# A change to a kernel

A Trainium2 kernel in raw Bass. Each change is traced through the code before it is run; then its result is given, and at the end why.

## The inputs

From the reference program:

~~~python
D_MODEL = 2048
BATCH = 1
SEQ = 256
DEPTH = 1
DEC_BATCH = 8
DEC_SEQ = 8
PAST_LEN = 256
PAGE_SIZE = 128
MIX_WIDTH = D_MODEL
ATTN_WIDTH = MIX_WIDTH // 2
POOL_WIDTH = MIX_WIDTH - ATTN_WIDTH
N_HEADS = 8
HEAD_DIM = ATTN_WIDTH // (2 * N_HEADS)
V_DIM = 2 * HEAD_DIM
ROT_DIM = HEAD_DIM // 4
ROPE_THETA = 500000.0
POOL_WINDOWS = (2, 4, 8, 16)
N_POOL_GROUPS = len(POOL_WINDOWS)
POOL_GROUP_WIDTH = POOL_WIDTH // N_POOL_GROUPS
POOL_HIST = max(POOL_WINDOWS) - 1
IN_WIDTH = 3 * ATTN_WIDTH + POOL_WIDTH
D_FF = 4 * D_MODEL
N_MOD = 6
Q_BLOCK = 128
EPS = 1e-6
kernel_name = "hymba_diffattn_pool_decoder_step"
_drawn_inputs = setup_inputs
def setup_inputs(seed: int = 0) -> dict:
    key = jax.random.key(seed)
    ks = jax.random.split(key, 28)
    n_pages = PAST_LEN // PAGE_SIZE
    n_used = DEC_BATCH * n_pages
    n_phys = (n_used * 5) // 4
    def nrm(k, shape, s):
        return jax.random.normal(k, shape, jnp.float32) * s
    def gain(k, shape):
        return 1.0 + 0.05 * jax.random.normal(k, shape, jnp.float32)
    page_table = jax.random.permutation(ks[7], n_phys)[:n_used].reshape(DEC_BATCH, n_pages).astype(jnp.int32)
    return {
        "x_prompt": nrm(ks[0], (BATCH, SEQ, D_MODEL), 1.0),
        "x_sample": nrm(ks[1], (DEC_BATCH, DEC_SEQ, D_MODEL), 1.0),
        "cache_k": nrm(ks[2], (DEPTH, n_phys, PAGE_SIZE, N_HEADS, 2 * HEAD_DIM), 1.0),
        "cache_v": nrm(ks[3], (DEPTH, n_phys, PAGE_SIZE, N_HEADS, V_DIM), 1.0),
        "state_pool": nrm(ks[4], (DEPTH, DEC_BATCH, POOL_HIST, POOL_WIDTH), 1.0),
        "page_table": page_table,
        "c_prompt": nrm(ks[5], (BATCH, D_MODEL), 1.0),
        "c_sample": nrm(ks[6], (DEC_BATCH, D_MODEL), 1.0),
        "w_ada": nrm(ks[8], (DEPTH, D_MODEL, N_MOD * D_MODEL), 0.5 * D_MODEL ** -0.5),
        "b_ada": nrm(ks[9], (DEPTH, N_MOD * D_MODEL), 0.01),
        "g_pre_mix": gain(ks[10], (DEPTH, D_MODEL)),
        "w_in": nrm(ks[11], (DEPTH, D_MODEL, IN_WIDTH), D_MODEL ** -0.5),
        "lambda_q1": nrm(ks[12], (DEPTH, HEAD_DIM), 0.1),
        "lambda_k1": nrm(ks[13], (DEPTH, HEAD_DIM), 0.1),
        "lambda_q2": nrm(ks[14], (DEPTH, HEAD_DIM), 0.1),
        "lambda_k2": nrm(ks[15], (DEPTH, HEAD_DIM), 0.1),
        "g_subln": gain(ks[16], (DEPTH, V_DIM)),
        "w_pool": nrm(ks[17], (DEPTH, N_POOL_GROUPS, POOL_GROUP_WIDTH, POOL_GROUP_WIDTH), POOL_GROUP_WIDTH ** -0.5),
        "pool_scale": gain(ks[18], (DEPTH, POOL_WIDTH)),
        "w_out": nrm(ks[19], (DEPTH, MIX_WIDTH, D_MODEL), MIX_WIDTH ** -0.5),
        "g_post_mix": gain(ks[20], (DEPTH, D_MODEL)),
        "g_pre_ffn": gain(ks[21], (DEPTH, D_MODEL)),
        "w_ff1": nrm(ks[22], (DEPTH, D_MODEL, D_FF), D_MODEL ** -0.5),
        "w_ff2": nrm(ks[23], (DEPTH, D_FF, D_MODEL), D_FF ** -0.5),
        "g_post_ffn": gain(ks[24], (DEPTH, D_MODEL)),
    }
def setup_inputs(seed=0):
    import zlib
    import numpy as np
    out = dict(_drawn_inputs(seed))
    spreads = {}
    factors = {'b_ada': 3.722,
     'lambda_q1': 4.184,
     'lambda_q2': 189.112,
     'lambda_k2': 3.123,
     'g_subln': 5.7,
     'pool_scale': 5.326,
     'g_post_mix': 3.906,
     'g_pre_ffn': 3.647,
     'g_post_ffn': 4.078}
    for name, (base, spread) in spreads.items():
        noise = np.random.default_rng([zlib.crc32(name.encode()), seed]).standard_normal(out[name].shape)
        drawn = base * np.exp(spread * noise) if base else spread * noise
        out[name] = __import__('jax').numpy.asarray(drawn.astype(out[name].dtype))
    for name, factor in factors.items():
        out[name] = (out[name] * factor).astype(out[name].dtype)
    return out
~~~

## The kernel

This version passes the check below. Parts that the changes do not touch are left out, as marked.

~~~python
import concourse.bass as bass
from concourse import mybir
import numpy as np
P = 128
D = 2048
KT = D // P
NP_, NS = 256, 64
T = NP_ + NS
SEQS, STEPS = 8, 8
NSEQ = 1 + SEQS
HEADS, HD = 8, 64
PAST, PAGE, PAGES = 256, 128, 2
# ... lines 13 to 17 left out
SCALE = HD ** -0.5
EPS = 1e-6
# ... lines 20 to 28 stand in the diff
TOKENS = [0, 128, 192]
PARTED = 12
PAIRS = KT // 2
UNITS = [(0, 1), (1, 2)] + [(2 * g, 2 * g + 2) for g in range(1, PAIRS)]
Q_C4 = QUARTERS
# ... lines 34 to 40 stand in the diff
C_ID, C_DIAG = 0, 128
C_NEWMASK, C_M0, C_M1 = 256, 512, 513
C_FIX, C_END = 514, 578
G_PRE_MIX, G_POST_MIX, G_PRE_FFN, G_POST_FFN, G_POOL, G_SUB, G_END = 0, 16, 32, 48, 64, 72, 73
class Steps:
    def __init__(self, eng, sem):
        self.eng, self.sem, self.base, self.n = eng, sem, 0, 0
    def mark(self, instruction):
        instruction.then_inc(self.sem, 1)
        self.n += 1
    def wait(self):
        self.eng.wait_ge(self.sem, self.base + self.n)
    def then(self, instruction):
        self.mark(instruction)
        self.wait()
    def enter(self, i, per):
        self.start, self.per = self.base + self.n, per
        self.base, self.n = self.start + i * per, 0
    def leave(self, turns):
        assert self.n == self.per, self.n
        self.base, self.n = self.start + turns * self.per, 0
def decoder_step(nc, stream, x_cm, c_cm, kc, vc, table_pg, state_cm, w_pool, bias, gains, lam4, trig, consts,
# ... lines 63 to 65 left out
    ds = bass.ds
# ... lines 67 to 78 left out
    w_hi = [own(f"w_hi{q}", [P, 1024], f32r) for q in range(4)]
    w_lo = [own(f"w_lo{q}", [P, 1024], f32r) for q in range(4)]
    R_H = region(2 * KT * T * 4)
    h_hi, h_lo = at("h_hi", [P, KT, T], f32r, R_H), at("h_lo", [P, KT, T], f32r, R_H + KT * T * 4)
    pool_w = at("pool_w", [P, POOL_GROUPS, 2, 256], f32, R_H)
    x_scaled, m_scaled = at("x_scaled", [P, KT, T], f32, R_H), at("m_scaled", [P, KT, T], f32, R_H + KT * T * 4)
    R_C = region(2 * KT * T * 4)
    m_hi, m_lo = at("m_hi", [P, KT, T], f32r, R_C), at("m_lo", [P, KT, T], f32r, R_C + KT * T * 4)
    v_cm = at("v_cm", [P, HEADS, T], f32, R_C)
# ... lines 88 to 90 left out
    squares = at("squares", [P, KT, T], f32, R_C)
    normed = at("normed", [P, KT, T], f32, R_C + KT * T * 4)
# ... lines 93 to 103 left out
    q_cm, k_cm = back[:, 0:HEADS, :], back[:, HEADS:KT, :]
# ... lines 105 to 109 left out
    R_S = region(5120)
# ... lines 111 to 117 left out
    pair = [at(f"pair{n}", [P, 2, T], f32, R_S + n * 2 * T * 4) for n in range(2)]
    relu = [at(f"relu{n}", [P, T], f32, R_S + n * T * 4) for n in range(2)]
    relu2 = [at(f"relu2{n}", [P, T], f32, R_S + (2 + n) * T * 4) for n in range(2)]
    R_T = region(3 * T * 4)
    cos_sin = at("cos_sin", [P, 2, T], f32, R_T)
    rstd = at("rstd", [P, T], f32, R_T + 2 * T * 4)
# ... lines 124 to 126 left out
    mod = own("mod", [P, 24, 4, NSEQ])
    gate = own("gate", [P, KT, NSEQ])
    scale2 = own("scale2", [P, KT, NSEQ])
    tab = own("tab", [P, C_END])
    gain = own("gain", [P, G_END])
# ... lines 132 to 150 left out
    QUARTER_BANKS = [bank[0], bank[1], bank[3], bank[7]]
# ... lines 152 to 155 left out
    def S(name):
        return nc.alloc_semaphore(name)
    raw_loaded = [[S(f"raw_loaded{s}_{h}") for h in range(2)] for s in range(4)]
    slot_used = [S(f"slot_used{s}") for s in range(4)]
    half_free = S("half_free")
# ... lines 161 to 167 stand in the diff
    parts_summed, parts_copied = S("parts_summed"), S("parts_copied")
    squared, meaned, rooted, normed_s, rstd_s = S("squared"), S("meaned"), S("rooted"), S("normed_s"), S("rstd_s")
    ada_copied, sel_done, mod_done = S("ada_copied"), S("sel_done"), S("mod_done")
    part_turned, part_done = S("part_turned"), S("part_done")
    gate_done, mod_sum = S("gate_done"), S("mod_sum")
    prompt_mod, sample_mod, h_hi_s, h_ready = S("prompt_mod"), S("sample_mod"), S("h_hi_s"), S("h_ready")
# ... lines 174 to 201 left out
    def use_of(use, off):
        return off % 4, use + off // 4
# ... lines 204 to 228 stand in the diff
        k = ap9.shape[1]
        return ap9[:, :, 1:NSEQ].unsqueeze(2).to_broadcast([P, k, STEPS, SEQS])
    def mod_of(first_block):
        return mod[:, first_block:first_block + 4, :, :].rearrange("p b t s -> p (b t) s")
    GATE1, SCALE2, SHIFT2, GATE2 = 8, 12, 16, 20
    def wait_piece(eng, n):
        who = PIECES[n][0]
        eng.wait_ge(x_dve if who == "dve" else x_pool, sum(1 for p in PIECES[:n + 1] if p[0] == who))
# ... lines 237 to 240 left out
    def out_next(t, j):
        if j < 3:
            return OUT_C4 + t, out_use(t), SUPER[j + 1], j + 1
        return (OUT_C4 + t + 1, out_use(t + 1), SUPER[0], 0) if t + 1 < OUT_GROUPS else first_chunk(0)
    block = nc.Block()
# ... lines 246 to 251 stand in the diff
                for h in range(2):
                    half = slice(h * 1024, (h + 1) * 1024)
                    sp.dma_start(raw[s][:, half], stream[ds(4 * i + s, 1), :, half].rearrange("a p n -> p (a n)")).then_inc(
                        raw_loaded[s][h], 16)
        for n, (_, first, end) in enumerate(PIECES):
            wait_piece(sp, n)
            sp.dma_start(y_out[:, first:end, :], x[:, first:end, :]).then_inc(y_stored, 16)
        sp.wait_ge(y_stored, 16 * len(PIECES))
    @block.scalar
    def _(act):
# ... lines 262 to 278 stand in the diff
        def root(src, need_mean, width):
            act.wait_ge(meaned, need_mean)
            act.activation(rstd[:, :], src, ACT.Sqrt, bias=eps, scale=1.0 / width).then_inc(rooted, 1)
        def ada_copy(nb, use, off):
            slot, u = use_of(use, off)
            act.wait_ge(slot_used[slot], 2 * u + 4)
            act.wait_ge(sel_done, nb + 1)
            act.activation(ada_rows[:, :], ADA[:, :], ACT.Copy).then_inc(ada_copied, 1)
        def hi_half(c4, use, off, j, h):
            slot, u = use_of(use, off)
            act.wait_ge(raw_loaded[slot][h], 16 * (u + 1))
            act.wait_ge(half_free, 8 * c4 + (2 * j + h + 1))
            act.activation(w_hi[2 * (j % 2) + h][:, :], raw[slot][:, h * 1024:(h + 1) * 1024], ACT.Copy).then_inc(
                hi_ready, 1)
        def block4(c4, use, offs, following, evac, t):
            for j in range(4):
                if j < 3:
                    nxt = (c4, use, offs[j + 1], j + 1)
                else:
                    nxt = following
                if nxt is not None:
                    for h in range(2):
                        hi_half(*nxt, h)
                wait_chunk(act, c4, j)
# ... lines 303 to 334 stand in the diff
            done = fill_ada(f)[1]
            if done is not None and done < PARTED:
                ada_copy(done, fill(f)[1], fill(f)[2] - 1)
        def evac_fill(f):
            c4, _, _, j = fill(f)
# ... lines 340 to 452 left out
        def evac_out(c4, j, t):
            n = 4 * t + j
            act.wait_ge(sq_summed, n + 1)
            act.activation(out_sq[j % 2][:, :], bank[j % 2][:, 0:T], ACT.Square).then_inc(out_squared, 1)
            act.wait_ge(sample_gated, n + 1)
            freed(act.activation(back[:, n, 0:NP_], bank[j % 2][:, 0:NP_], ACT.Copy, scale=gate[:, n, 0:1]), j)
            act.wait_ge(bank_free[j % 2], 2 * c4 + (BANK_LEAD + j // 2 + 2))
            act.wait_ge(gated_summed, n)
            act.activation(gated_sq[:, :], back[:, n, :], ACT.Square).then_inc(gated_squared, 1)
        def ffn_first(g):
# ... lines 463 to 469 stand in the diff
                for h in range(2):
                    hi_half(*out_next(t, j), h)
# ... lines 472 to 480 left out
        act.activation(root_t, SQ_SUMS, ACT.Sqrt, bias=eps, scale=1.0 / KT).then_inc(rooted, 1)
        scale_m(KT - 1)
        act.wait_ge(total_done, 1)
        act.activation(root_t, total_t, ACT.Sqrt, bias=eps, scale=1.0 / KT).then_inc(rooted, 1)
        shift = mod_of(SHIFT2)
# ... lines 486 to 531 left out
        def mlp_group(g, following, first=False, last=False):
# ... lines 533 to 550 left out
        mlp_group(0, ffn_first(1), first=True)
# ... lines 552 to 555 left out
        act.activation(root_t, LAST_SUMS, ACT.Sqrt, bias=eps, scale=1.0 / KT).then_inc(rooted, 1)
# ... lines 557 to 559 left out
    def _(dve):
        mine = Steps(dve, dstep)
# ... lines 562 to 582 left out
        mine.mark(dve.tensor_scalar(gain[:, G_SUB:G_SUB + 1], gain[:, G_SUB:G_SUB + 1], 1.0 - LAM_INIT, None, ALU.mult))
        def invert_root(turn):
# ... lines 585 to 593 stand in the diff
            dve.tensor_reduce(out, MODT[:, :].rearrange("p (t k s) -> p t s k", t=4, k=4)[:, :, 0:NSEQ, :], AX.X,
                              ALU.add).then_inc(mod_sum, 1)
            dve.wait_ge(mod_sum, nb + 1)
            dve.tensor_tensor(out, out,
                              ada_bias[:, ds(nb, 1), :].rearrange("p a t -> p (a t)").unsqueeze(2).to_broadcast(
                                  [P, 4, NSEQ]), ALU.add).then_inc(mod_done, 1)
        def mod_part(p, use, off):
            slot, u = use_of(use, off)
# ... lines 602 to 607 left out
        def lo_half(c4, use, off, j, h):
            slot, u = use_of(use, off)
            dve.wait_ge(hi_ready, 8 * c4 + (2 * j + h + 1))
            q = 2 * (j % 2) + h
            dve.tensor_tensor(w_lo[q][:, :], raw[slot][:, h * 1024:(h + 1) * 1024], w_hi[q][:, :],
                              ALU.subtract).then_inc(slot_used[slot], 1)
        def block4(c4, use, offs, following, evac, t):
            for j in range(4):
                nxt = (c4, use, offs[j + 1], j + 1) if j < 3 else following
                if nxt is not None:
                    for h in range(2):
                        lo_half(*nxt, h)
# ... lines 620 to 702 stand in the diff
                dve.wait_ge(roped, turn)
            mine.mark(dve.tensor_tensor(rope[2][:, :], src, cos_sin[:, 0, :], ALU.mult))
            mine.mark(dve.stream_shuffle(rope[1][:, :], src, swap))
            mine.wait()
            mine.then(dve.tensor_tensor(rope[3][:, :], rope[1][:, :], cos_sin[:, 1, :], ALU.mult))
            dve.tensor_tensor(dst, rope[2][:, :], rope[3][:, :], ALU.add).then_inc(roped, 1)
# ... lines 709 to 715 stand in the diff
        def rotate_q(f):
            if f < 8:
                wait_evac(fill(f)[0], fill(f)[3])
# ... lines 719 to 849 left out
        attn_lo(slice(4, 8), slice(0, NP_), 2)
# ... lines 851 to 863 stand in the diff
                dve.tensor_tensor(total[:, :], total[:, :], part, ALU.add).then_inc(done, 1)
# ... lines 865 to 922 left out
        shift = mod_of(SHIFT2)
# ... lines 924 to 935 left out
        def pair_gated(g):
            tiles = slice(2 * g, 2 * g + 2)
# ... lines 938 to 943 left out
        def pair_added(g):
            tiles = slice(2 * g, 2 * g + 2)
            dve.wait_ge(pair_mixed, 2 * g + 1)
            dve.tensor_tensor(mixed[:, :, :], x_scaled[:, tiles, :], mixed[:, :, :], ALU.add).then_inc(pair_mixed, 1)
        def unit_scaled(n):
            first, end = UNITS[n]
            count, at_ = end - first, first % 2
            dve.wait_ge(pair_mixed, first + 1 if n < 2 else first + 2)
# ... lines 952 to 958 stand in the diff
            part = seq_view(pair[n % 2][:, 0:count, NP_:T])
            dve.tensor_tensor(part, part, bcast_seq(shift[:, first:end, :]), ALU.add).then_inc(unit_shifted, 1)
        def unit_lo(n):
            first, end = UNITS[n]
# ... lines 963 to 965 left out
            dve.tensor_tensor(h_lo[:, first:end, :], u[:, 0:end - first, :], h_hi[:, first:end, :], ALU.subtract).then_inc(
# ... lines 967 to 1021 left out
        def mlp_group(g, following, first=False, last=False):
# ... lines 1023 to 1050 left out
                evac = evac_ff2_first
            if last:
# ... lines 1053 to 1059 stand in the diff
            block4(c4 + 7, use + 8, PLAIN, following, evac, 3)
        mlp_group(0, ffn_first(1), first=True)
# ... lines 1062 to 1068 left out
        for name, first, end in PIECES:
            if name == "dve":
                parts = PARTS[:, 0:end - first, :]
                mine.then(dve.tensor_tensor(parts, back[:, first:end, :], wide(RSTD3, end - first), ALU.mult))
                dve.tensor_tensor(x[:, first:end, :], x[:, first:end, :], parts, ALU.add).then_inc(x_dve, 1)
# ... lines 1074 to 1076 left out
    def _(pool):
        mine = Steps(pool, pstep)
        pool.dma_start(pages_sb[:, :], table_pg).then_inc(pg_loaded, 16)
        mine.then(pool.memset(k_cm, 0.0))
# ... lines 1081 to 1105 stand in the diff
        pool.wait_ge(v_stored, 16)
        pool.wait_ge(vt_evac, 6)
        def load_pages(cache, dst, b, sems):
            for pg in range(PAGES):
                n = b * PAGES + pg
                page = pool.value_load(pages_sb[0:1, n:n + 1], min_val=0, max_val=cache.shape[0] - 1)
                pool.dma_start(dst[:, b % 2, pg, :], cache[ds(page, 1), :, :].rearrange("a p n -> p (a n)")).then_inc(
# ... lines 1113 to 1166 left out
                    load_pages(vc, v_pages, b, v_loaded)
        pool_tile(7)
# ... lines 1169 to 1175 stand in the diff
            pool.tensor_tensor(seq_view(x_scaled[:, tiles, NP_:T]), seq_view(x[:, tiles, NP_:T]), bcast_seq(scale2[:, tiles, :]),
                               ALU.mult).then_inc(x_scaled_s, 1)
        for n in range(KT):
            tiles = slice(n, n + 1)
# ... lines 1180 to 1184 left out
        for name, first, end in PIECES:
# ... lines 1186 to 1190 left out
    def _(pe):
        def sum_parts(turn):
            pieces = [(4 * g, 4 * g + 4) for g in range(4)]
            n = 0
            for piece, (first, end) in enumerate(pieces):
                pe.wait_ge(squared, 4 * turn + piece + 1)
                for k in range(first, end):
                    rows = slice(n % 4 * 32, n % 4 * 32 + 32)
                    last = pe.matmul(bank[5][rows, 0:T], ones[:, 0:32], squares[:, k, :], start=(n < 4), stop=(n >= KT - 4))
                    n += 1
            last.then_inc(parts_summed, 1)
        def mean_of_parts(turn):
            pe.wait_ge(parts_copied, turn + 1)
            pe.matmul(bank[5][:, 0:T], ones[:, :], rstd[:, :], start=True, stop=True).then_inc(meaned, 1)
        def ada_chunk(nb, use, off, a):
            slot, u = use_of(use, off)
            if a == 0:
                pe.wait_ge(ada_copied, nb + 1)
            for kk in range(4):
                if kk % 2 == 0:
                    pe.wait_ge(raw_loaded[slot][kk // 2], 16 * (u + 1))
                last = pe.matmul(ADA[32 * kk:32 * kk + NSEQ, :], silu_c[:, 4 * a + kk, :],
                                 raw[slot][:, kk * 512:(kk + 1) * 512], start=(a == 0), stop=(a == 3))
            last.then_inc(slot_used[slot], 2)
# ... lines 1215 to 1228 left out
        def ada_turn(nb):
            pe.wait_ge(ada_copied, nb + 2)
            pe.wait_ge(mod_done, nb + 1)
            for t in range(4):
                last = pe.transpose(MODT[:, t * P:(t + 1) * P], ada_rows[:, t * P:(t + 1) * P], ident)
            last.then_inc(sel_done, 1)
# ... lines 1235 to 1247 left out
        def super_tile(c4, use, p, k, j, xh, xl, ready, between=None):
# ... lines 1249 to 1256 left out
        def plain4(c4, use, xh, xl, ready, between=None):
# ... lines 1258 to 1261 left out
                        between()
        pe.wait_ge(ones_set, 1)
# ... lines 1264 to 1311 stand in the diff
                    ada_chunk(nb, use, place, a)
                else:
                    k = 4 * (nb - PARTED) + a
                    ada_part_chunk(0, use, place, k, k == 0)
# ... lines 1316 to 1325 stand in the diff
                ada_turn(done)
# ... lines 1327 to 1333 stand in the diff
                pe.wait_ge(vt_evac, t - 1)
            rows = P if tile < 2 else NS
# ... lines 1336 to 1339 left out
        def scores(h):
# ... lines 1341 to 1345 left out
            for qt in range(2):
                for m in range(2):
                    rows = slice(m * HD, (m + 1) * HD)
# ... lines 1349 to 1505 left out
        def first_product(c, k, i):
            c4, _, _, j = first_chunk(c)
# ... lines 1508 to 1515 left out
        for i in range(2):
            pe.wait_ge(bank_free[i], 2 * FFN_C4 + (BANK_LEAD + 1))
        for c in range(4):
            c4, use, off, j = first_chunk(c)
            slot, u = use_of(use, off)
            for h in range(2):
                pe.wait_ge(slot_used[slot], 2 * u + (3 + h))
# ... lines 1523 to 1529 stand in the diff
                for k, i in order:
# ... lines 1531 to 1541 left out
        def hidden_wait(g):
            def wait(h, part):
                pe.wait_ge(hidden, 16 * g + (2 + 8 * h + 4 * part + 4))
# ... lines 1545 to 1550 left out
        def mlp_group(g, first=False, last=False):
# ... lines 1552 to 1564 left out
        mlp_group(0, first=True)
# ... lines 1566 to 1573 left out
def shape_tables():
    tab = np.zeros((P, C_END), np.float32)
    rows = np.arange(P)
# ... lines 1577 to 1593 left out
    for p in range(P):
        d = p % HD
        if d < rot:
            ang = (pos * inv[d % (rot // 2)]).astype(np.float32)
# ... lines 1598 to 1618 stand in the diff
        out = []
        for n in range(len(products) + len(ada)):
            out.append(products[places.index(n)] if n in places else ada.pop(0))
# ... lines 1622 to 1634 stand in the diff
        up = [chunk(w_ff1, 16 * g + n) for n in range(16)]
        if g == 0:
            up[:4] = [quarter_chunk(w_ff1, c, range(4)) for c in range(4)]
        places, blocks = [(FIRST, (20, 21)), (SUPER, (22,)), (SUPER, (23,)), (PLAIN, ())][g]
# ... lines 1639 to 1643 left out
def kernel(**inputs):
# ... lines 1645 to 1650 left out
    arrays = {
# ... lines 1652 to 1656 left out
        "table_pg": a["page_table"].reshape(1, SEQS * PAGES),
        "state_cm": np.ascontiguousarray(a["state_pool"][0].reshape(SEQS, HIST, 8, P).transpose(3, 2, 1, 0)).reshape(
# ... lines 1659 to 1665 stand in the diff
        "trig": trig,
        "consts": tab,
# ... lines 1668 to 1675 left out
    def rows(cm):
# ... lines 1677 to 1685 left out
~~~

## The check

Each version is built for the chip and then run in the instruction-level simulator with its race detector on. The run must end, and the outputs must be finite and agree with the reference within bounds. A version can fail by a data race, a semaphore race, a deadlock, NaN or inf, wrong values, a read of memory that it has not written, or a refusal by the build. The simulator fills memory that was never written with NaN and refuses most reads of bytes that still belong to an earlier tile.

## Change 1, to the kernel above

~~~diff
--- before.py
+++ after.py
@@ -20,9 +20,12 @@
 MASKED = -1e30
 GROUPS = 4
 QUARTERS, Q_GROUPS, U_GROUPS, OUT_GROUPS = 4, 2, 2, 4
-STREAM = 8 + 12 * QUARTERS + 12 * Q_GROUPS + 8 * (U_GROUPS + OUT_GROUPS) + 36 * GROUPS
+SLICES = 2 * QUARTERS
+STREAM = 4 + 12 * QUARTERS + 12 * Q_GROUPS + 12 + 8 + 8 * OUT_GROUPS + 36 * GROUPS
+SLICED = [0, 3, 6, 9]
+SLICED_ADA = [[1, 2, 4, 5], [7, 8, 10, 11]]
+NORMED = [(0, 2), (2, 4), (4, 8), (8, 12), (12, 16)]
 DENSE = [2, 5, 8, 11]
-DENSE_ADA = [[0, 1, 3, 4], [6, 7, 9, 10]]
 SUPER = [1, 3, 5, 7]
 PLAIN = [0, 1, 2, 3]
 FIRST, FIRST_ADA = [0, 5, 8, 11], [[1, 2, 3, 4], [6, 7, 9, 10]]
@@ -34,7 +37,7 @@
 U_C4 = Q_C4 + Q_GROUPS
 OUT_C4 = U_C4 + U_GROUPS
 FFN_C4 = OUT_C4 + OUT_GROUPS
-BANK_LEAD = 4 * QUARTERS - 2 * Q_C4
+BANK_LEAD = 8 * QUARTERS - 2 * Q_C4
 U_ORDER = [6, 7, 4, 5, 2, 3, 0, 1]
 PIECES = [("dve", 0, 4), ("pool", 11, 13), ("dve", 4, 8), ("pool", 13, 15), ("dve", 8, 11), ("pool", 15, KT)]
 PAIR_FILLS = [[10], [11, 12], [13, 14], [15]]
@@ -161,7 +164,8 @@
     bank_free = [S(f"bank_free{b}") for b in range(4)]
     first_done = S("first_done")
     hi_ready = S("hi_ready")
-    x_loaded, c_loaded, tables_loaded, pg_loaded = S("x_loaded"), S("c_loaded"), S("tables_loaded"), S("pg_loaded")
+    x_loaded = [S(f"x_loaded{g}") for g in range(4)]
+    c_loaded, tables_loaded, pg_loaded = S("c_loaded"), S("tables_loaded"), S("pg_loaded")
     lam_loaded, trig_loaded, sums_zeroed = S("lam_loaded"), S("trig_loaded"), S("sums_zeroed")
     ones_set, c_exped, silu_done, lam_pred, lam_summed, lam_exped = [S(n) for n in (
         "ones_set", "c_exped", "silu_done", "lam_pred", "lam_summed", "lam_exped")]
@@ -204,25 +208,24 @@
     def wait_chunk(eng, c4, j):
         eng.wait_ge(half_free, 8 * c4 + (2 * j + 6))
     def quarter_use(g):
-        return 2 + 3 * g
+        return 1 + 3 * g
     def out_use(n):
-        return 2 + 3 * (QUARTERS + Q_GROUPS) + 2 * (U_GROUPS + n)
+        return 1 + 3 * (QUARTERS + Q_GROUPS + 1) + 2 + 2 * n
     def ffn_use(g):
         if isinstance(g, int) and g == 0:
             return out_use(OUT_GROUPS)
         return out_use(OUT_GROUPS) + 1 + 9 * g
     def fill(f):
-        if f < 8:
-            return Q_C4 + f // 4, 2 + 3 * (QUARTERS + f // 4), DENSE[f % 4], f % 4
-        n = f // 4 - 2
-        return U_C4 + n, 2 + 3 * (QUARTERS + Q_GROUPS) + 2 * n, SUPER[f % 4], f % 4
+        places = DENSE if f < 12 else SUPER
+        return Q_C4 + f // 4, quarter_use(QUARTERS + f // 4) if f < 16 else out_use(0), places[f % 4], f % 4
     def fill_ada(f):
         c4, use, off, j = fill(f)
-        if f < 8:
-            nb = 10 + 2 * (f // 4) + j // 2
+        if f < 12:
+            nb = 9 + 2 * (f // 4) + j // 2
             return [(nb, off - 2, 2 * (j % 2)), (nb, off - 1, 2 * (j % 2) + 1)], nb if j % 2 else None
-        nb = 14 + f // 4 - 2
-        return [(nb, off - 1, j)], nb if j == 3 else None
+        return [(15, off - 1, j)], 15 if j == 3 else None
+    def normed_by(n):
+        return sum(1 for first, _ in NORMED if first <= 2 * n)
     def seq_view(ap):
         return ap.rearrange("p k (q b) -> p k q b", b=SEQS)
     def bcast_seq(ap9):
@@ -246,6 +249,8 @@
     block.__enter__()
     @block.sync
     def _(sp):
+        for g in range(4):
+            sp.dma_start(x[:, 4 * g:4 * g + 4, :], x_cm[:, 4 * g:4 * g + 4, :]).then_inc(x_loaded[g], 16)
         with sp.Fori(0, STREAM // 4) as i:
             for s in range(4):
                 sp.wait_ge(slot_used[s], 2 * i + 2)
@@ -262,17 +267,16 @@
         mine = Steps(act, astep)
         act.dma_start(silu_c[:, :, :], c_cm).then_inc(c_loaded, 16)
         act.dma_start(lam_in[:, :], lam4).then_inc(lam_loaded, 16)
-        act.dma_start(x[:, :, :], x_cm).then_inc(x_loaded, 16)
         for dst, src in ((tab[:, :], consts), (gain[:, :], gains), (ada_bias[:, :, :], bias)):
             act.dma_start(dst, src).then_inc(tables_loaded, 16)
         act.wait_ge(c_loaded, 16)
         act.activation(c_exp[:, :, :], silu_c[:, :, :], ACT.Exp, scale=-1.0).then_inc(c_exped, 1)
         act.wait_ge(lam_summed, 1)
         act.activation(lam_e, bank[6][:, 0:2], ACT.Exp, scale=float(P)).then_inc(lam_exped, 1)
-        def square_all(src, loaded, need):
+        def square_all():
             for g in range(4):
-                act.wait_ge(loaded, need(g))
-                act.activation(squares[:, 4 * g:4 * g + 4, :], src[:, 4 * g:4 * g + 4, :], ACT.Square).then_inc(squared, 1)
+                act.wait_ge(x_loaded[g], 16)
+                act.activation(squares[:, 4 * g:4 * g + 4, :], x[:, 4 * g:4 * g + 4, :], ACT.Square).then_inc(squared, 1)
         def copy_parts(turn):
             act.wait_ge(parts_summed, turn + 1)
             act.activation(rstd[:, :], bank[5][:, 0:T], ACT.Copy).then_inc(parts_copied, 1)
@@ -303,32 +307,44 @@
                 evac(c4, j, t)
         def freed(ins, j):
             ins.then_inc(bank_free[j % 2], 1)
-        square_all(x, x_loaded, lambda g: 16)
+        square_all()
         copy_parts(0)
         root(bank[5][:, 0:T], 1, KT / 4)
+        def slice_h(n):
+            act.wait_ge(gate_done, n + 1)
+            act.wait_ge(normed_s, normed_by(n))
+            act.wait_ge(mod_done, n + 2)
+            for k in range(2):
+                tile = normed[:, 2 * n + k, 0:NP_]
+                act.activation(tile, tile, ACT.Identity, bias=mod[:, n, 2 + k, 0:1], scale=gate[:, 2 * n + k, 0:1]).then_inc(
+                    prompt_mod, 1)
+            act.wait_ge(prompt_mod, 2 * n + 2)
+            act.wait_ge(sample_mod, n + 1)
+            act.activation(h_hi[:, 2 * n:2 * n + 2, :], normed[:, 2 * n:2 * n + 2, :], ACT.Copy).then_inc(h_hi_s, 1)
         ada_copy(0, 0, 3)
-        ada_copy(1, 1, 3)
-        def h_hi_part(count, first):
-            act.wait_ge(prompt_mod, count)
-            act.wait_ge(sample_mod, count)
-            act.activation(h_hi[:, ds(first, 4), :], normed[:, ds(first, 4), :], ACT.Copy).then_inc(h_hi_s, 1)
-        h_hi_part(1, 0)
-        for h in range(2):
-            hi_half(0, quarter_use(0), DENSE[0], 0, h)
+        hi_half(0, quarter_use(0), SLICED[0], 0, 0)
+        slice_h(0)
+        hi_half(0, quarter_use(0), SLICED[0], 0, 1)
         act.dma_start(cos_sin[:, :, :], trig).then_inc(trig_loaded, 16)
-        def quarter(g, following, more):
+        def slice_chunks(n):
+            g, i = n // 2, n % 2
             use = quarter_use(g)
-            for j in range(4):
-                if j == 3 and more:
-                    h_hi_part(g + 2, 4 * g + 4)
-                nxt = (g, use, DENSE[j + 1], j + 1) if j < 3 else following
-                for h in range(2):
-                    hi_half(*nxt, h)
-                if j % 2 == 0:
-                    ada_copy(2 + 2 * g + j // 2, use, DENSE_ADA[j // 2][3])
-        with act.Fori(0, QUARTERS - 1) as g:
-            quarter(g, (g + 1, quarter_use(g + 1), DENSE[0], 0), True)
-        quarter(QUARTERS - 1, fill(0), False)
+            if n == SLICES - 1:
+                following = fill(0)
+            elif i:
+                following = (g + 1, quarter_use(g + 1), SLICED[0], 0)
+            else:
+                following = (g, use, SLICED[2], 2)
+            return (g, use, SLICED[2 * i + 1], 2 * i + 1), following
+        for n in range(SLICES):
+            second, following = slice_chunks(n)
+            for h in range(2):
+                hi_half(*second, h)
+            ada_copy(n + 1, quarter_use(n // 2), SLICED_ADA[n % 2][3])
+            hi_half(*following, 0)
+            if n + 1 < SLICES:
+                slice_h(n + 1)
+            hi_half(*following, 1)
         def hi_fill(f, h):
             hi_half(*fill(f), h)
         def ada_fill(f):
@@ -463,7 +479,7 @@
             return (FFN_C4 + 8 * g, ffn_use(g), SUPER[0], 0)
         def ffn_last():
             return (FFN_C4 + 8 * (GROUPS - 1), ffn_use(GROUPS - 1), PLAIN[0], 0)
-        act.wait_ge(gate_done, 6)
+        act.wait_ge(gate_done, SLICES + 2)
         for t in range(OUT_GROUPS):
             for j in range(4):
                 n = 4 * t + j
@@ -585,9 +601,6 @@
             dve.wait_ge(rooted, turn + 1)
             dve.reciprocal(rstd[:, :], rstd[:, :]).then_inc(rstd_s, 1)
             dve.wait_ge(rstd_s, turn + 1)
-        def times_rstd(dst, src, g):
-            return dve.tensor_tensor(dst[:, 4 * g:4 * g + 4, :], src[:, 4 * g:4 * g + 4, :],
-                                     rstd[:, :].unsqueeze(1).to_broadcast([P, 4, T]), ALU.mult)
         def mod_add(nb):
             out = mod[:, ds(nb, 1), :, :].rearrange("p a t s -> p (a t) s")
             dve.wait_ge(sel_done, nb + 2)
@@ -620,83 +633,67 @@
                 evac(c4, j, t)
         def wait_evac(c4, j):
             dve.wait_ge(bank_free[j % 2], 2 * c4 + (BANK_LEAD + j // 2 + 2))
-        def scale_gain(first_block, g0):
-            dve.scalar_tensor_tensor(gate[:, :, :], mod_of(first_block), 1.0,
-                                     gain[:, g0:g0 + KT].unsqueeze(2).to_broadcast([P, KT, NSEQ]),
-                                     ALU.add, ALU.mult).then_inc(gate_done, 1)
         def gate_gain(first_block, g0):
             dve.tensor_tensor(gate[:, :, :], mod_of(first_block), gain[:, g0:g0 + KT].unsqueeze(2).to_broadcast(
                 [P, KT, NSEQ]), ALU.mult).then_inc(gate_done, 1)
-        def low_of_h(count, first):
-            dve.wait_ge(h_hi_s, count)
-            dve.tensor_tensor(h_lo[:, ds(first, 4), :], normed[:, ds(first, 4), :], h_hi[:, ds(first, 4), :],
+        def low_of_h(n):
+            dve.wait_ge(h_hi_s, n + 1)
+            dve.tensor_tensor(h_lo[:, 2 * n:2 * n + 2, :], normed[:, 2 * n:2 * n + 2, :], h_hi[:, 2 * n:2 * n + 2, :],
                               ALU.subtract).then_inc(h_ready, 1)
-        def scale_quarter(q):
-            tiles = ds(4 * q, 4)
-            dve.scalar_tensor_tensor(gate[:, tiles, :], mod[:, ds(2 * q, 1), :, :].rearrange("p a t s -> p (a t) s"), 1.0,
-                                     gain[:, ds(4 * q + G_PRE_MIX, 4)].unsqueeze(2).to_broadcast([P, 4, NSEQ]),
+        def slice_gate(n):
+            mod_add(n)
+            dve.wait_ge(mod_done, n + 2)
+            dve.scalar_tensor_tensor(gate[:, 2 * n:2 * n + 2, :], mod[:, n, 0:2, :], 1.0,
+                                     gain[:, G_PRE_MIX + 2 * n:G_PRE_MIX + 2 * n + 2].unsqueeze(2).to_broadcast([P, 2, NSEQ]),
                                      ALU.add, ALU.mult).then_inc(gate_done, 1)
-            dve.wait_ge(gate_done, q + 1)
-            part = normed[:, tiles, 0:NP_]
-            mine.mark(dve.tensor_tensor(part, part, gate[:, tiles, 0:1].to_broadcast([P, 4, NP_]), ALU.mult))
-        def shift_quarter(q):
-            part = normed[:, ds(4 * q, 4), 0:NP_]
-            dve.wait_ge(mod_done, 2 * q + 3)
-            mine.wait()
-            dve.tensor_tensor(part, part, mod[:, ds(2 * q + 1, 1), :, 0:1].rearrange("p a t s -> p (a t) s").to_broadcast(
-                [P, 4, NP_]), ALU.add).then_inc(prompt_mod, 1)
+        def times_rstd(first, end):
+            dve.tensor_tensor(normed[:, first:end, :], x[:, first:end, :],
+                              rstd[:, :].unsqueeze(1).to_broadcast([P, end - first, T]), ALU.mult).then_inc(normed_s, 1)
         invert_root(0)
-        mod_add(0)
-        times_rstd(normed, x, 0).then_inc(normed_s, 1)
-        dve.wait_ge(normed_s, 1)
-        dve.wait_ge(mod_done, 2)
-        scale_quarter(0)
-        mod_add(1)
-        shift_quarter(0)
-        low_of_h(1, 0)
-        for h in range(2):
-            lo_half(0, quarter_use(0), DENSE[0], 0, h)
-        for g in range(1, 4):
-            times_rstd(normed, x, g).then_inc(normed_s, 1)
-        dve.wait_ge(normed_s, 4)
+        for first, end in NORMED[:3]:
+            times_rstd(first, end)
+        slice_gate(0)
+        lo_half(0, quarter_use(0), SLICED[0], 0, 0)
+        low_of_h(0)
+        lo_half(0, quarter_use(0), SLICED[0], 0, 1)
+        for first, end in NORMED[3:]:
+            times_rstd(first, end)
+        dve.wait_ge(normed_s, len(NORMED))
         dve.wait_ge(sums_zeroed, 2)
-        def sum_tiles(g, j, h):
-            for i in range(2):
-                if i == 0:
-                    dve.wait_ge(first_done, 8 * g + (2 * j + h + 1))
+        def sum_tiles(n, jj, h):
+            half = 4 * n + 2 * jj + h
+            for i in range(4):
+                if i < 3:
+                    dve.wait_ge(first_done, 3 * half + i + 1)
                 else:
-                    dve.wait_ge(half_free, 8 * g + (2 * j + h + 5))
-                n, b = 4 * (j % 2) + 2 * h + i, 2 * h + i
-                tile = v_cm[:, n, :] if j < 2 else k_cm[:, n, :]
-                dve.tensor_tensor(tile, QUARTER_BANKS[b][:, 0:T], tile, ALU.add).then_inc(bank_free[b], 1)
-        def quarter(g, following, more):
+                    dve.wait_ge(half_free, half + 5)
+                tile = (v_cm, k_cm)[jj][:, 4 * h + i, :]
+                dve.tensor_tensor(tile, QUARTER_BANKS[i][:, 0:T], tile, ALU.add).then_inc(bank_free[i], 1)
+        def slice_chunks(n):
+            g, i = n // 2, n % 2
             use = quarter_use(g)
-            for j in range(4):
-                nxt = (g, use, DENSE[j + 1], j + 1) if j < 3 else following
-                if j == 3:
-                    mod_add(3 + 2 * g)
-                    if more:
-                        shift_quarter(g + 1)
-                    sum_tiles(g, j, 0)
-                    if more:
-                        low_of_h(g + 2, 4 * g + 4)
-                lo_half(*nxt, 0)
-                if j < 3:
-                    lo_half(*nxt, 1)
-                    sum_tiles(g, j, 0)
-                sum_tiles(g, j, 1)
-                if j == 3:
-                    lo_half(*nxt, 1)
-                if j == 1:
-                    mod_add(2 + 2 * g)
-                if j == 2 and more:
-                    dve.wait_ge(mod_done, 2 * g + 4)
-                    scale_quarter(g + 1)
-        with dve.Fori(0, QUARTERS - 1) as g:
-            mine.enter(g, 1)
-            quarter(g, (g + 1, quarter_use(g + 1), DENSE[0], 0), True)
-        mine.leave(QUARTERS - 1)
-        quarter(QUARTERS - 1, fill(0), False)
+            if n == SLICES - 1:
+                following = fill(0)
+            elif i:
+                following = (g + 1, quarter_use(g + 1), SLICED[0], 0)
+            else:
+                following = (g, use, SLICED[2], 2)
+            return (g, use, SLICED[2 * i + 1], 2 * i + 1), following
+        for n in range(SLICES):
+            second, following = slice_chunks(n)
+            for h in range(2):
+                lo_half(*second, h)
+                sum_tiles(n, 0, h)
+            if n + 1 < SLICES:
+                slice_gate(n + 1)
+            else:
+                mod_add(n + 1)
+            lo_half(*following, 0)
+            sum_tiles(n, 1, 0)
+            if n + 1 < SLICES:
+                low_of_h(n + 1)
+            sum_tiles(n, 1, 1)
+            lo_half(*following, 1)
         swap = list(range(8, 16)) + list(range(8)) + list(range(16, 32))
         def rotate(src, dst, turn):
             if turn:
@@ -709,7 +706,7 @@
         def rotate_k(f):
             if f == 0:
                 for b in range(4):
-                    dve.wait_ge(bank_free[b], 4 * QUARTERS + 1)
+                    dve.wait_ge(bank_free[b], 4 * SLICES + 1)
                 dve.wait_ge(trig_loaded, 16)
             if f < 8:
                 rotate(k_cm[:, f, :], k_cm[:, f, :], 2 * f)
@@ -851,13 +848,14 @@
         for n in range(3, 8):
             pool_lo(n)
         dve.wait_ge(mod_done, GATE1 + 5)
-        dve.wait_ge(sample_mod, 4)
+        dve.wait_ge(sample_mod, SLICES)
+        dve.wait_ge(prompt_mod, 2 * SLICES)
         gate_gain(GATE1, G_POST_MIX)
         dve.wait_ge(part_done, 1)
         dve.scalar_tensor_tensor(scale2[:, :, :], mod_of(SCALE2), 1.0,
                                  gain[:, G_PRE_FFN:G_PRE_FFN + KT].unsqueeze(2).to_broadcast([P, KT, NSEQ]),
                                  ALU.add, ALU.mult).then_inc(gate_done, 1)
-        dve.wait_ge(gate_done, 6)
+        dve.wait_ge(gate_done, SLICES + 2)
         def add_to(total, part, n, done, before=0):
             if n:
                 dve.wait_ge(done, before + n)
@@ -952,7 +950,7 @@
             if n == 0:
                 dve.wait_ge(rstd2_wide, 1)
             if n > 1:
-                dve.wait_ge(h_ready, 4 + n - 1)
+                dve.wait_ge(h_ready, SLICES + n - 1)
             u = pair[n % 2][:, 0:count, :]
             dve.tensor_tensor(u, mixed[:, at_:at_ + count, :], wide(RSTD2, count), ALU.mult).then_inc(unit_done, 1)
             dve.wait_ge(unit_done, n + 1)
@@ -1053,7 +1051,7 @@
                 evac = evac_last
                 dve.wait_ge(part_done, 3)
                 gate_gain(GATE2, G_POST_FFN)
-                dve.wait_ge(gate_done, 7)
+                dve.wait_ge(gate_done, SLICES + 3)
                 mine.then(dve.memset(sq_sum[:, :], 0.0))
             with dve.Fori(0, 3) as t:
                 block4(c4 + 4 + t, use + 5 + t, PLAIN, (c4 + 5 + t, use + 6 + t, 0, 0), evac, t)
@@ -1081,25 +1079,23 @@
         pool.memset(small[:, 29:30], 0.0).then_inc(sums_zeroed, 1)
         pool.wait_ge(meaned, 1)
         pool.memset(v_cm[:, :, :], 0.0).then_inc(sums_zeroed, 1)
-        def modulate_part(count, gates, g, shift):
-            pool.wait_ge(gate_done, gates)
-            pool.wait_ge(normed_s, count)
-            tiles = slice(4 * g, 4 * g + 4)
-            part = seq_view(normed[:, tiles, NP_:T])
-            mine.then(pool.tensor_tensor(part, part, bcast_seq(gate[:, tiles, :]), ALU.mult))
-            pool.wait_ge(mod_done, 2 * g + 3)
-            pool.tensor_tensor(part, part, bcast_seq(shift), ALU.add).then_inc(sample_mod, 1)
-        modulate_part(1, 1, 0, mod[:, 1, :, :])
-        for g in range(1, 4):
-            modulate_part(g + 1, g + 1, g, mod[:, 2 * g + 1, :, :])
-        pool.wait_ge(normed_s, 4)
+        def modulate_slice(n):
+            pool.wait_ge(gate_done, n + 1)
+            pool.wait_ge(normed_s, normed_by(n))
+            pool.wait_ge(mod_done, n + 2)
+            part = seq_view(normed[:, 2 * n:2 * n + 2, NP_:T])
+            mine.then(pool.tensor_tensor(part, part, bcast_seq(gate[:, 2 * n:2 * n + 2, :]), ALU.mult))
+            pool.tensor_tensor(part, part, bcast_seq(mod[:, n, 2:4, :]), ALU.add).then_inc(sample_mod, 1)
+        for n in range(SLICES):
+            modulate_slice(n)
+        pool.wait_ge(normed_s, len(NORMED))
         mine.then(pool.memset(u_p[:, :, 0:HIST], 0.0))
         pool.wait_ge(roped, 2)
         pool.dma_start(u_s[:, :, 0:HIST * SEQS], state_cm).then_inc(state_loaded, 16)
         pool.wait_ge(state_loaded, 16)
         pool.memset(small[:, 30:31], 0.0).then_inc(hist_set, 1)
         for b in range(4):
-            pool.wait_ge(bank_free[b], 4 * QUARTERS + 1)
+            pool.wait_ge(bank_free[b], 4 * SLICES + 1)
         pool.wait_ge(roped, 4)
         pool.dma_start(v_out, v_cm[:, :, :]).then_inc(v_stored, 16)
         pool.wait_ge(pg_loaded, 16)
@@ -1169,7 +1165,7 @@
         pool.wait_ge(y_done, 8)
         pool.wait_ge(dpv_done, 4)
         pool.dma_start(x[:, :, :], x_cm).then_inc(x_again, 16)
-        pool.wait_ge(gate_done, 6)
+        pool.wait_ge(gate_done, SLICES + 2)
         pool.wait_ge(x_again, 16)
         for g in range(4):
             tiles = slice(4 * g, 4 * g + 4)
@@ -1264,48 +1260,42 @@
         pe.wait_ge(lam_pred, 1)
         pe.matmul(bank[6][:, 0:2], ones[0:HD, :], lam_pr[:, :], start=True, stop=True).then_inc(lam_summed, 1)
         pe.wait_ge(silu_done, 1)
-        for a in range(3):
+        sum_parts(0)
+        mean_of_parts(0)
+        for a in range(4):
             ada_chunk(0, 0, a, a)
-        sum_parts(0)
-        ada_chunk(0, 0, 3, 3)
-        mean_of_parts(0)
         pe.wait_ge(tables_loaded, 48)
         ada_turn(0)
-        for a in range(4):
-            ada_chunk(1, 1, a, a)
-        ada_turn(1)
         def h_wait(h, part):
-            pe.wait_ge(h_ready, 2 * h + (part + 1))
-        def first_ada(g, use, pair):
-            ada_chunk(2 + 2 * g + pair // 2, use, DENSE_ADA[pair // 2][2 * (pair % 2)], 2 * (pair % 2))
-        first_ada(0, quarter_use(0), 0)
+            pe.wait_ge(h_ready, SLICES)
         with pe.Fori(0, QUARTERS) as g:
             use = quarter_use(g)
-            for j in range(4):
-                a = 2 * (j % 2) + 1
-                ada_chunk(2 + 2 * g + j // 2, use, DENSE_ADA[j // 2][a], a)
-                if j == 0:
-                    pe.wait_ge(h_ready, g + 1)
-                slot, u = use_of(use, DENSE[j])
-                for h in range(2):
-                    pe.wait_ge(slot_used[slot], 2 * u + (3 + h))
-                    q = 2 * (j % 2) + h
-                    for i in range(2):
-                        pe.wait_ge(bank_free[2 * h + i], 4 * g + (j + 1))
-                        for k in range(4):
-                            for n, (w, v) in enumerate(((w_hi, h_hi), (w_hi, h_lo), (w_lo, h_hi))):
-                                last = pe.matmul(QUARTER_BANKS[2 * h + i][:, 0:T], w[q][:, (4 * i + k) * P:(4 * i + k + 1) * P],
-                                                 v[:, ds(4 * g + k, 1), :].rearrange("p a t -> p (a t)"),
-                                                 start=(k == 0 and n == 0), stop=(k == 3 and n == 2))
-                        last.then_inc(half_free if i else first_done, 1)
-                        if j == 3 and h == 0 and i == 0:
-                            ada_turn(3 + 2 * g)
-                    if h == 0 and j < 3:
-                        first_ada(g, use, j + 1)
-                    elif h == 0:
-                        first_ada(g + 1, use + 3, 0)
-                if j == 1:
-                    ada_turn(2 + 2 * g)
+            def slice_tiles(i, jj, h, tiles):
+                j = 2 * i + jj
+                slot, u = use_of(use, SLICED[j])
+                q = 2 * (j % 2) + h
+                pe.wait_ge(slot_used[slot], 2 * u + (3 + h))
+                for b in tiles:
+                    pe.wait_ge(bank_free[b], 8 * g + (2 * j + h + 1))
+                    for k in range(2):
+                        for n, (w, v) in enumerate(((w_hi, h_hi), (w_hi, h_lo), (w_lo, h_hi))):
+                            last = pe.matmul(QUARTER_BANKS[b][:, 0:T], w[q][:, (2 * b + k) * P:(2 * b + k + 1) * P],
+                                             v[:, ds(4 * g + (2 * i + k), 1), :].rearrange("p a t -> p (a t)"),
+                                             start=(k == 0 and n == 0), stop=(k == 1 and n == 2))
+                    last.then_inc(first_done if b < 3 else half_free, 1)
+            for i in range(2):
+                nb, places = 2 * g + (i + 1), SLICED_ADA[i]
+                ada_chunk(nb, use, places[0], 0)
+                pe.wait_ge(h_ready, 2 * g + (i + 1))
+                slice_tiles(i, 0, 0, range(4))
+                ada_chunk(nb, use, places[1], 1)
+                ada_chunk(nb, use, places[2], 2)
+                slice_tiles(i, 0, 1, range(2))
+                ada_chunk(nb, use, places[3], 3)
+                slice_tiles(i, 0, 1, range(2, 4))
+                ada_turn(nb)
+                slice_tiles(i, 1, 0, range(4))
+                slice_tiles(i, 1, 1, range(4))
         def fill_half(f, h):
             def chunk_of(nb, use, place, a):
                 if nb < PARTED:
@@ -1316,10 +1306,10 @@
             c4, use, off, j = fill(f)
             adas, done = fill_ada(f)
             if h == 0:
-                for nb, place, a in adas[-1:]:
+                for nb, place, a in adas if f == 0 else adas[-1:]:
                     chunk_of(nb, use, place, a)
             product_half(c4, use, off, j, h, h_hi, h_lo, h_wait)
-            if h == 0 and f + 1 < 8:
+            if h == 0 and f + 1 < 12:
                 nb, place, a = fill_ada(f + 1)[0][0]
                 chunk_of(nb, fill(f + 1)[1], place, a)
             if h == 1 and done is not None and done < PARTED:
@@ -1327,7 +1317,7 @@
         for h in range(2):
             fill_half(0, h)
         for b in range(4):
-            pe.wait_ge(bank_free[b], 4 * QUARTERS + 1)
+            pe.wait_ge(bank_free[b], 4 * SLICES + 1)
         for t in range(6):
             tile, half = t // 2, t % 2
             if t >= 2:
@@ -1523,7 +1513,7 @@
             for n, (first, end) in enumerate(UNITS):
                 if first // 4 != c:
                     continue
-                pe.wait_ge(h_ready, 4 + n + 1)
+                pe.wait_ge(h_ready, SLICES + n + 1)
                 order = [(k, i) for k in range(first, end) for i in range(4)]
                 if n == len(UNITS) - 1:
                     order = [(k, i) for i in range(4) for k in range(first, end)]
@@ -1598,21 +1588,26 @@
             trig[p, 0] = np.cos(ang)
             trig[p, 1] = np.sin(ang) * (-1.0 if d < rot // 2 else 1.0)
     return tab, trig
-ADA_ORDER = [(1 - n % 2, n // 2) for n in range(8)] + [(part, n) for part in (2, 4, 3, 5) for n in range(4)]
+MOD_TILES = [[(part, 2 * n + k) for part in (1, 0) for k in range(2)] for n in range(SLICES)]
+MOD_TILES += [[(part, 4 * n + k) for k in range(4)] for part in (2, 4, 3, 5) for n in range(4)]
 def weight_stream(w_ada, w_in, w_out, w_ff1, w_ff2):
     def ada_block(nb):
-        part, column = ADA_ORDER[nb]
         if nb >= PARTED:
-            rows = w_ada[column * 512:column * 512 + 512, part * D:(part + 1) * D].reshape(4, P, KT, 4, 32)
+            part, first = MOD_TILES[nb][0]
+            rows = w_ada[first * P:first * P + 512, part * D:(part + 1) * D].reshape(4, P, KT, 4, 32)
             return [rows[a].transpose(0, 2, 1, 3).reshape(P, 2048) for a in range(4)]
-        first = part * D + column * 512
-        part = w_ada[:, first:first + 512].reshape(4, 4, P, 512)
+        columns = np.concatenate([w_ada[:, part * D + tile * P:part * D + (tile + 1) * P] for part, tile in MOD_TILES[nb]], axis=1)
+        part = columns.reshape(4, 4, P, 512)
         return [part[a].transpose(1, 0, 2).reshape(P, 2048) for a in range(4)]
     def chunk(w, col, row=0):
         return w[row:row + D, col * P:(col + 1) * P].reshape(KT, P, P).transpose(1, 0, 2).reshape(P, 2048)
     def quarter_chunk(w, g, tiles):
         rows = w[g * 512:(g + 1) * 512]
         return np.concatenate([rows[:, c * P:(c + 1) * P].reshape(4, P, P).transpose(1, 0, 2).reshape(P, 512)
+                               for c in tiles], axis=1)
+    def slice_chunk(w, n, tiles):
+        rows = w[n * 256:(n + 1) * 256]
+        return np.concatenate([rows[:, c * P:(c + 1) * P].reshape(2, P, P).transpose(1, 0, 2).reshape(P, 256)
                                for c in tiles], axis=1)
     def place(products, places, blocks):
         ada = [c for nb in blocks for c in ada_block(nb)]
@@ -1622,13 +1617,14 @@
         return out
     first_q, first_k, first_v, first_u = 0, 8, 16, 24
     vk = [first_v + n for n in range(8)] + [first_k + n for n in range(8)]
-    chunks = ada_block(0) + ada_block(1)
+    chunks = ada_block(0)
     for g in range(QUARTERS):
-        chunks += place([quarter_chunk(w_in, g, vk[4 * j:4 * j + 4]) for j in range(4)], DENSE, (2 + 2 * g, 3 + 2 * g))
+        products = [slice_chunk(w_in, 2 * g + i, vk[8 * jj:8 * jj + 8]) for i in range(2) for jj in range(2)]
+        chunks += place(products, SLICED, (2 * g + 1, 2 * g + 2))
     for n in range(Q_GROUPS):
-        chunks += place([chunk(w_in, first_q + 4 * n + j) for j in range(4)], DENSE, (10 + 2 * n, 11 + 2 * n))
+        chunks += place([chunk(w_in, first_q + 4 * n + j) for j in range(4)], DENSE, (9 + 2 * n, 10 + 2 * n))
     for n in range(U_GROUPS):
-        chunks += place([chunk(w_in, first_u + U_ORDER[4 * n + j]) for j in range(4)], SUPER, (14 + n,))
+        chunks += place([chunk(w_in, first_u + U_ORDER[4 * n + j]) for j in range(4)], *((DENSE, (13, 14)), (SUPER, (15,)))[n])
     for n in range(OUT_GROUPS):
         chunks += place([chunk(w_out, 4 * n + j) for j in range(4)], SUPER, (16 + n,))
     for g in range(GROUPS):
@@ -1659,7 +1655,8 @@
             P, 8, HIST * SEQS),
         "w_pool": np.ascontiguousarray(a["w_pool"][0].reshape(POOL_GROUPS, 2, P, 256).transpose(2, 0, 1, 3)),
         "bias": np.ascontiguousarray(
-            a["b_ada"][0].reshape(6, 4, 4, P)[[p for p, _ in ADA_ORDER], [n for _, n in ADA_ORDER]].transpose(2, 0, 1)),
+            a["b_ada"][0].reshape(6, KT, P)[[[p for p, _ in b] for b in MOD_TILES], [[n for _, n in b] for b in MOD_TILES]].transpose(
+                2, 0, 1)),
         "gains": np.ascontiguousarray(np.concatenate(
             [a[n][0].reshape(-1, P) for n in ("g_pre_mix", "g_post_mix", "g_pre_ffn", "g_post_ffn", "pool_scale", "g_subln")]).T),
         "lam4": np.ascontiguousarray(np.stack([a[n][0] for n in ("lambda_q1", "lambda_q2", "lambda_k1", "lambda_k2")], 1)),
~~~

### Trace

1. Hunks in order.
- Constants: `STREAM`, `SLICED`, `SLICED_ADA`, `NORMED`; `DENSE_ADA` goes; `BANK_LEAD` goes from 8 to 24.
- `x_loaded` becomes four semaphores, and x is loaded in four DMAs by sp.
- `quarter_use`, `out_use`, `fill` and `fill_ada` are renumbered.
- ACT: `slice_h` does the prompt modulation in place; quarters become eight unrolled slices.
- DVE: `slice_gate`, `low_of_h(n)`, `times_rstd(first, end)`, and `sum_tiles` over four banks.
- Wait counts change on `h_ready`, `gate_done`, `bank_free`, `sample_mod`.
- Pool: `modulate_slice`. PE: sums first, then `slice_tiles`.
- Host: `MOD_TILES`, `slice_chunk`, bias order.

2. Stream length. `STREAM` = 4+48+24+12+8+32+144 = 272, or 68 turns of four. The host makes 4 for block 0, 4×(4+8), 2×12, one U group of 12, one of 8, then 4×8 and FFN. Uses: quarters at 1, 4, 7, 10; Q groups at 13, 16; U at 19 and 22; `out_use(0)` = 1+21+2 = 24. `fill(12)` gives `quarter_use(7)` = 22 and `fill(16)` gives 24. These agree.

3. Ada numbering. Quarters take blocks 1..8 (`(2 * g + 1, 2 * g + 2)`), fills 0..11 take 9..14, fills 12..15 take 15, and out starts at 16. `MOD_TILES` has eight scale/shift blocks, then part 2 at 8, part 4 at 12, part 3 at 16, part 5 at 20, matching `GATE1, SCALE2, SHIFT2, GATE2 = 8, 12, 16, 20`. Block n holds scale tiles 2n, 2n+1 in columns 0:2 and shift in 2:4, as `mod[:, n, 0:2, :]` and `mod[:, n, 2 + k, 0:1]` read them. The bias gather gives (24, 4, P), transposed to P, 24, 4. For parted blocks `first * P` is 512n, the old row start.

4. Weights. `slice_chunk` packs eight tiles of 256 columns; half h holds tiles 4h..4h+3. PE reads `w[q][:, (2 * b + k) * P:...]`, and DVE adds into `(v_cm, k_cm)[jj][:, 4 * h + i, :]`. `vk` lists v first, so jj=0 is v. Contraction tile `4 * g + (2 * i + k)` is rows 256(2g+i)+128k. Values agree.

5. Can the bank protocol slip? Each half adds one to each `bank_free[b]`, 32 in all; the first PE wait is 1, so one is present at the start. PE waits 8g+2j+h+1: 1 first, 32 last. Later waits of `4 * SLICES + 1` = 33 and `BANK_LEAD` = 32−8 = 24 with 2·4 added give 32 as base. `first_done` rises three per half and DVE waits `3 * half + i + 1`. `half_free` starts at 4 and DVE waits half+5 for the fourth bank. The Trainium skill states that matmuls start and complete in program order, so each count names one bank. No two engines share a bank at once.

6. Is the add into `v_cm` ordered with the previous slice's add? DVE alone gives no read-after-write guarantee; the skill warns of stale same-engine reads. Here the earlier add increments `bank_free[i]`, PE waits for it before the next matmul in that bank, and DVE waits for that matmul. The loop closes through PE.

7. Deadlock, n=0. ACT converts offset 0 half 0, then `slice_h(0)`; DVE runs `slice_gate(0)` first, needing `ada_turn(0)`, which needs `ada_copy(0, 0, 3)`, issued earlier on ACT. PE then does ada offset 1, waits `h_ready` 1, runs half 0, ada 2 and 4, two banks of half 1, ada 5, two more banks, `ada_turn(1)`. Offset 4 needs slot 0 freed by both low halves of offset 0, done before the slice loop. ACT's `ada_copy(1)` follows the second chunk's halves, whose `half_free` waits 3 and 4 are met initially. `hi_half` of offset 6 needs `half_free` 5, from the first half. `slice_h(1)` needs gate 2, produced after `sum_tiles(0, 0, 1)`, which PE feeds. No cycle.

8. Middle and last trips. At n=3 the following chunk is offset 0 of use 7, slot 0, freed by ada offset 8 on PE. At n=7 it is `fill(0)`, use 13 offset 2, slot 2, freed by ada offset 10; sp loads offset 1 there into slot 1 after product offset 9, whose low halves DVE has issued. `mod_add(8)` waits `sel_done` 10, reached by `ada_turn(8)`. The f == 0 branch issues both block 9 chunks.

9. `slice_h` operands: in-place `ACT.Identity` with [P,1] bias and scale, a form ScalarE accepts. Are the inputs ready? `normed_by` gives 1, 2, 3, 3, 4, 4, 5, 5, covering tile 2n+1 each time. `prompt_mod` 2n+2 and `sample_mod` n+1 stand before the copy. Pool touches only columns from `NP_`. DVE's `low_of_h` waits on the copy.

10. Does `gate` get overwritten too early? ACT now reads it; the new `dve.wait_ge(prompt_mod, 2 * SLICES)` covers those reads and `sample_mod` covers Pool.

11. x readers: DVE reads x after `rooted`, which follows all four squares, each behind its own `x_loaded[g]`. `squares` is overwritten by the `v_cm` memset after `meaned`, which follows the PE sums. Sums before the ada chunks cause no wait cycle: ACT needs only the earlier `lam_summed`.

12. Hidden spots. `h_hi_s` now ends at 8 and `normed_s` at 5; whether left-out lines such as those inside `unit_lo` use those counts is not shown. Also hidden are the DVE fill lines that must call `mod_add` for 9..11, now at f=1, 3, 5, and the calls of `ada_fill`. The printed ACT line uses `fill_ada(f)[1]` generically.

13. Weighing. No printed line fails. The riskiest new access is ACT's read of `gate` and `mod` against the later rewrite of `gate`, closed by the `prompt_mod` wait. A stale constant in an unseen line would show as a race, or a missing block 11 as a hang. The forecast is a pass.

Verdict before the run: it passes the check (chance of passing: 71 in 100).

### Result

The version passed the check. It also gave the right result on a Trainium2 chip.

## Why change 1 passed

A near version deadlocked:

~~~text
DeadlockException: Deadlock detected!
simulate(): machine quiescent with 28 timeline(s) still parked — deadlock:
  core 0 I-12437: parked on SemWait { wait: SyncWait { sync_type: semaphore, id: 108, ant_name: Some("slot_used0"), wait_mode: sem_ge_reg, wait_value: None, wait_reg: Some("SP_tmp_138") }, receive_overhead_ns: 0 }
  core 0 I-2926: parked on SemWait { wait: SyncWait { sync_type: semaphore, id: 118, ant_name: Some("hi_ready"), wait_mode: sem_ge_imm, wait_value: Some(65), wait_reg: None }, receive_overhead_ns: 7 }
[cut]
~~~

From that version to this one:

~~~diff
--- before.py
+++ after.py
@@ -218,5 +218,5 @@
     def fill(f):
         places = DENSE if f < 12 else SUPER
-        return Q_C4 + f // 4, quarter_use(QUARTERS + f // 4), places[f % 4], f % 4
+        return Q_C4 + f // 4, quarter_use(QUARTERS + f // 4) if f < 16 else out_use(0), places[f % 4], f % 4
     def fill_ada(f):
         c4, use, off, j = fill(f)
~~~

The riskiest spot is `fill(f)` one past the last fill. U groups now differ in size: 12 chunks at use 19 and 8 at use 22, so the output stream starts at `out_use(0)` = 24. `quarter_use(QUARTERS + f // 4) if f < 16 else out_use(0)` returns that 24 for `f` = 16.

Without the branch, as in the near version, `quarter_use(8)` = 1 + 24 = 25, one turn late. The chunk is at offset `SUPER[0]` = 1, slot 1. ACT's `act.wait_ge(raw_loaded[slot][h], 16 * (u + 1))` then asks for 416 where 400 marks the right turn.

The message fits: `hi_ready` 65 = 8·8 + 1 is exactly `lo_half`'s wait for `OUT_C4` = 8, `j` = 0, `h` = 0, so DVE stands at the first output product, which ACT has not converted. SP stands at `slot_used0`, likely for turn 25, unable to load what ACT asks for. ACT's own wait is in the cut part, so that link is likely rather than shown.

The old kernel was protected because `fill` added `2 * n` for U groups of two uses each, which ran on into `out_use(0)`. The rule comes from the code: every engine must name a chunk by the use at which the host's stream places it.

The trace in hindsight. The forecast was right. Step 2 decided it: it worked out that "`fill(16)` gives 24", equal to 1+21+2, which is the one value the near version got wrong. Recounting gives the same 272 chunks and 68 turns, 32 bank adds, `BANK_LEAD` 24, `half_free` 5 for offset 6, `sel_done` 10 for `mod_add(8)`, and 1, 2, 3, 3, 4, 4, 5, 5 for `normed_by`.

Steps 5 and 7 lean on starting semaphore values whose increments are left out. Step 12 left open the unseen `h_hi_s` and `normed_s` counts and the unseen `mod_add` calls for 9 to 11; the pass settles that none of them failed in this run.

To carry over. When groups of a shared weight stream change size, recompute the place of the chunk one past each group, as the prefetch names it, against the order in which the host lays the chunks out.
